# A change to a kernel

A Trainium2 kernel in raw Bass. Each change is traced through the code before it is run; then its result is given, and at the end why.

## The inputs

From the reference program:

~~~python
D_MODEL = 1024
BATCH = 1
SEQ = 256
DEPTH = 2
N_A = DEPTH // 2
N_B = DEPTH - N_A
H_A = 16
NOPE_A = 64
ROPE_A = 32
V_A = 64
Q_LORA = 768
KV_LORA = 256
WIDTH_A = H_A * V_A
QBLOCK = 128
H_B = 16
HD_B = 64
WIDTH_B = H_B * HD_B
MOBA_BLOCK = 256
MOBA_TOPK = 3
QCHUNK = 8
THETA = 10000.0
LN_EPS = 1e-5
RMS_EPS = 1e-6
ALPHA = (2 * DEPTH) ** 0.25
BETA = (8 * DEPTH) ** (-0.25)
DEPTH_2 = 1
EPS = 1e-6
GRID_W = 64
D_MIX = D_MODEL
GLA_HEADS = 4
GLA_DK = 64
GLA_DV = 128
GLA_KEY_WIDTH = GLA_HEADS * GLA_DK
GLA_WIDTH = GLA_HEADS * GLA_DV
GLA_GATE_RANK = 16
GLA_GATE_NORM = 16.0
GLA_CHUNK = 64
ATT_HEADS = 8
ATT_KV_HEADS = 2
ATT_HEAD_DIM = 64
ATT_WIDTH = ATT_HEADS * ATT_HEAD_DIM
ATT_KV_WIDTH = ATT_KV_HEADS * ATT_HEAD_DIM
Q_BLOCK = 128
ROPE_THETA = 10000.0
N_GROUPS = 8
EXPERTS_PER_GROUP = 8
N_EXPERTS = N_GROUPS * EXPERTS_PER_GROUP
TOP_K = 2
D_EXPERT = 512
MOE_BLOCK = 128
D_IN = 2336
_drawn_inputs = setup_inputs
def setup_inputs(seed=0):
    out = dict(first_inputs(seed))
    for name, value in second_inputs(seed + 1).items():
        if name != "x":
            out[name + "_2"] = value
    return out
def setup_inputs(seed=0):
    import zlib
    import numpy as np
    out = dict(_drawn_inputs(seed))
    spreads = {}
    factors = {'mla_q_norm': 8.0,
     'mla_kv_norm': 8.0,
     'gla_up_fwd_bias_2': 3.324,
     'gla_up_bwd_bias_2': 2.951,
     'gla_out_gain_2': 6.815,
     'q_norm_gain_2': 3.028,
     'k_norm_gain_2': 4.171,
     'att_out_gain_2': 3.177,
     'norm2_gain_2': 2.891,
     'b_group_2': 6.954,
     'b_expert_2': 8.0,
     'final_gain_2': 2.834}
    for name, (base, spread) in spreads.items():
        noise = np.random.default_rng([zlib.crc32(name.encode()), seed]).standard_normal(out[name].shape)
        drawn = base * np.exp(spread * noise) if base else spread * noise
        out[name] = __import__('jax').numpy.asarray(drawn.astype(out[name].dtype))
    for name, factor in factors.items():
        out[name] = (out[name] * factor).astype(out[name].dtype)
    return out
~~~

## The kernel

This version passes the check below. Parts that the changes do not touch are left out, as marked.

~~~python
from contextlib import ExitStack
import numpy as np
import concourse.bass as bass
from concourse import mybir
ALU = mybir.AluOpType
ACT = mybir.ActivationFunctionType
AX = mybir.AxisListType
F32 = mybir.dt.float32
F32R = mybir.dt.float32r
BF16 = mybir.dt.bfloat16
I32 = mybir.dt.int32
P = 128
D = 1024
SEQ = 256
TILES = SEQ // P
KD = D // P
# ... lines 17 to 31 left out
NG, EPG = 8, 8
NE = NG * EPG
FE = 512
SLOTS = 32
GROUP = 4
ROUNDS = NE // GROUP
PASSES = SEQ // SLOTS
BIG = 1e30
RING = 6
FRONT = 4
FRONT_SLOT = (4, 0, 2, 3)
SLOT = 4096
LAG = 2
BLOCKS = (
# ... lines 46 to 55 left out
JOBS = []
# ... lines 57 to 66 left out
JOB = {job: n for n, job in enumerate(JOBS)}
def block_of(job):
    name, b, _ = job
    first = min(i for i, x in enumerate(BLOCKS) if x[0] == name)
# ... lines 71 to 110 left out
    src, dst = i[:, None], i[None, :]
# ... lines 112 to 129 left out
    at, out = 0, {}
# ... lines 131 to 134 left out
def build(nc, t):
    where, const_cols = const_layout()
    with ExitStack() as ctx:
        def sb(name, shape, dt=F32):
            return ctx.enter_context(nc.sbuf_tensor(name, shape, dt))
        def sem(name):
            return ctx.enter_context(nc.semaphore(name))
        bank = [ctx.enter_context(nc.psum_tensor(f"bank{i}", [P, 512], F32)) for i in range(8)]
# ... lines 143 to 153 left out
        ring = sb("ring", [P, RING, SLOT])
        ring_lo = shared("ring_lo", [P, RING, SLOT], ring_at)
        consts = sb("consts", [P, const_cols])
        res = sb("res", [P, TILES, D])
# ... lines 158 to 162 left out
        spare = sb("spare", [P, 2, SLOT])
        def within_spare(name, shape, at, dt=F32):
# ... lines 165 to 179 left out
        early_down = nc.alloc_sbuf_tensor_at("early_down", [P, SLOT], F32, offset=val_at)
# ... lines 181 to 185 left out
        tmp = sb("tmp", [P, 2, 1024])
        small = sb("small", [P, 512])
# ... lines 188 to 194 left out
        router_b = sb("router_b", [P, NG + NE])
        pick_gain = sb("pick_gain", [P, KD])
        rank = sb("rank", [P, TILES, NE])
        gates = sb("gates", [P, TILES, NE])
        largest = sb("largest", [P, 1], I32)
        def const(name):
            a, n = where[name]
            return consts[:, a:a + n]
        ident = const("ident")
# ... lines 204 to 226 left out
        final_row = tmp[:, 1, :]
        extra = qk.rearrange("p (m n) -> p m n", m=2)
        picked = expert_area[:, 0:1024].rearrange("p (c s) -> p c s", c=KD)
        weighted = expert_area[:, 1280:1536].rearrange("p (t s) -> p t s", t=2)
        back = expert_area[:, 1536:1792]
        act_g = expert_area[:, 1792:1920]
        hidden = expert_area[:, 1920:2048]
        unused = consts[:, where["cum_fwd"][0]:where["iota"][0]]
        expert_out = unused[:, 0:1024]
        hidden_t = unused[:, 1024:1152]
# ... lines 237 to 239 left out
        top1, best1, top1_negative, top2, best2, ratio = (small[:, a:a + 2] for a in (168, 170, 172, 174, 176, 178))
        share, share1, share2 = (small[:, a:a + 2] for a in (180, 182, 184))
        logits = small[:, 0:2 * (NG + NE)].rearrange("p (t n) -> p t n", t=TILES)
        routing = tmp[:, 0, :].rearrange("p (t n) -> p t n", t=TILES)
# ... lines 244 to 255 stand in the diff
        ident_landed = sem("ident_landed")
        consts_landed = sem("consts_landed")
        gains_landed = sem("gains_landed")
        ln_landed = sem("ln_landed")
        row_landed = sem("row_landed")
# ... lines 261 to 267 left out
        proj_in_sbuf = sem("proj_in_sbuf")
# ... lines 269 to 308 left out
        routed_ready = sem("routed_ready")
        logits_in_psum = sem("logits_in_psum")
        mask_ready = sem("mask_ready")
        tops_ready = sem("tops_ready")
        gates_exp = sem("gates_exp")
        rank_moved = sem("rank_moved")
        ranks_in_psum = sem("ranks_in_psum")
        total_in_psum = sem("total_in_psum")
# ... lines 317 to 324 stand in the diff
        picked_in_psum = sem("picked_in_psum")
        picked_ready = sem("picked_ready")
        back_in_psum = sem("back_in_psum")
        back_ready = sem("back_ready")
        hidden_in_psum = sem("hidden_in_psum")
        silu_done = sem("silu_done")
        hidden_ready = sem("hidden_ready")
        hidden_t_in_psum = sem("hidden_t_in_psum")
        hidden_t_ready = sem("hidden_t_ready")
        down_in_psum = sem("down_in_psum")
        down_drained_act = sem("down_drained_act")
        down_drained_dve = sem("down_drained_dve")
        last_landed = [sem(f"last_landed{i}") for i in range(4)]
        last_weighted_ready = sem("last_weighted_ready")
        last_back_in_psum = sem("last_back_in_psum")
# ... lines 340 to 349 stand in the diff
        out_stored = sem("out_stored")
# ... lines 351 to 353 left out
        for name, n in (("x", 4), ("gains", 1), ("latents", 4), ("q_a", 8), ("k_a", 8), ("att_a", 32), ("o_a", 4),
                        ("x1", 4), ("k_b", 4), ("q_b", 4), ("att_b", 32), ("o_b", 4), ("u", 4),
# ... lines 356 to 361 stand in the diff
        OUT0 = {"a": 0, "b": 4, "g": 8}
# ... lines 363 to 401 left out
        def _(sp):
            sp.dma_start(consts[:, 0:P], t["consts"][:, 0:P]).then_inc(ident_landed, 16)
# ... lines 404 to 428 left out
            for b, (name, kc, first, n) in enumerate(BLOCKS):
# ... lines 430 to 435 left out
                dst = ring[:, slot_of(b), 0:kc * n].rearrange("p (c n) -> p c n", c=kc)
# ... lines 437 to 442 left out
            def gate_or_up(name, e, dst, signal):
                src = t[name][0, bass.ds(e, 1)].rearrange("e (p c) f -> p (e c f)", c=KD)
                sp.dma_start(dst, src).then_inc(signal, 16)
            def down(e, dst, signal):
                src = t["w_down_2"][0, bass.ds(e, 1)].rearrange("e (a p k) n -> p (e a) (k n)", a=2, k=2)
                sp.dma_start(dst.rearrange("p (a n) -> p a n", a=2), src).then_inc(signal, 16)
            def load_expert(e, parity, gate_up_free, down_free):
                gate_up_free()
                for k, name in enumerate(("w_gate_2", "w_up_2")):
                    gate_or_up(name, e, ring[:, 3 * parity + k, :], gate_up_landed[parity])
                down_free()
                down(e, ring[:, 5 - 3 * parity, :], down_landed[parity])
            def projected(name, b):
                sp.wait_ge(proj_in_psum, JOB[name, b, TILES - 1] + 1)
            def hidden_taken(count):
                return lambda: sp.wait_ge(hidden_in_psum, count)
            def down_taken(count):
                return lambda: sp.wait_ge(down_in_psum, count)
            def load_further_experts(first, rounds, before=0):
                with sp.Fori(0, rounds) as r:
                    for i in range(GROUP):
                        taken = before + first + GROUP * r + (GROUP - 1 + i)
                        load_expert(GROUP * r + (first + GROUP + i), i % 2, hidden_taken(taken), down_taken(taken))
            def load_last_expert():
                e = NE - 1
                gate_up = ring[:, 3:5, :].rearrange("p m (c f) -> p m c f", c=KD)
                hidden_taken(e - 1)()
                src = t["w_gate_2"][0, e].rearrange("(p c) f -> p c f", c=KD)
                sp.dma_start(gate_up[:, 0], src).then_inc(last_landed[0], 16)
                src = t["w_up_2"][0, e].rearrange("(p c) f -> p c f", c=KD)
                for half in range(2):
                    at = slice(4 * half, 4 * half + 4)
                    sp.dma_start(gate_up[:, 1, at], src[:, at]).then_inc(last_landed[half], 16)
                down_taken(e - 1)()
                src = t["w_down_2"][0, e].rearrange("(a p k) n -> a p (k n)", a=2, k=2)
                for half in range(2):
                    sp.dma_start(ring[:, 2, 2048 * half:2048 * half + 2048], src[half]).then_inc(
                        last_landed[2 + half], 16)
            def load_first_experts():
# ... lines 482 to 487 left out
                sp.wait_ge(decay_in_psum, 2)
                sp.wait_ge(gqa_ready, 2)
                gate_or_up("w_up_2", 3, spare[:, 1, :], first_gate_up_landed[3])
                sp.wait_ge(gla_summed, 2)
                down(2, early_down[:], first_down_landed[2])
                gate_or_up("w_up_2", 1, extra[:, 1, :], first_gate_up_landed[1])
                sp.wait_ge(scores_in_psum, UNIT0["g"] + UNITS_G)
                gate_or_up("w_gate_2", 1, extra[:, 0, :], first_gate_up_landed[1])
                sp.wait_ge(gla_gated, 2)
                sp.wait_ge(out_in_psum, OUT0["g"] + TILES)
                gate_or_up("w_gate_2", 3, spare[:, 0, :], first_gate_up_landed[3])
                projected("w_out_2", 0)
# ... lines 500 to 522 stand in the diff
            load_last_expert()
            sp.wait_ge(routing_ready, 1)
            most = sp.value_load(largest[0:1, 0:1], min_val=0, max_val=SEQ)
            with sp.If(most > SLOTS):
# ... lines 527 to 530 left out
            for n in range(4):
                tile, half = n // 2, slice(512 * (n % 2), 512 * (n % 2) + 512)
                sp.wait_ge(out_ready, n + 1)
                sp.dma_start(t["out"][0, tile * P:(tile + 1) * P, half], wide[:, tile, half]).then_inc(out_stored, 16)
            sp.wait_ge(out_stored, 16 * 4)
        @block.gpsimd
        def _(pool):
# ... lines 538 to 553 left out
            def zero_other_heads():
                pool.wait_ge(proj_in_psum, JOB["moba_w_in", 0, 1] + 1)
# ... lines 556 to 572 left out
        def _(act):
# ... lines 574 to 587 left out
            def load_row(dst, src, signal):
                act.dma_start(dst, src.rearrange("(a n) -> a n", a=1).to_broadcast([P, src.shape[0]])).then_inc(
                    signal, 16)
# ... lines 591 to 600 left out
            def link(ins):
                chain[0] += 1
                ins.then_inc(act_chain, 1)
                act.wait_ge(act_chain, chain[0])
# ... lines 605 to 763 left out
            act.wait_ge(proj_in_sbuf, JOB["moba_w_o", 1, 1] + 1)
# ... lines 765 to 772 left out
            for tile in range(TILES):
# ... lines 774 to 777 left out
                nc.scalar.activation(log, log, ACT.Ln, bias=const("ones")[:, 0:1]).then_inc(decay_log, 1)
            for tile in range(TILES):
# ... lines 780 to 782 left out
                nc.scalar.mul(gla_qk[:, tile, GW:512], src[:, GW:512], norm1(tile)).then_inc(proj_in_sbuf, 1)
            for tile in range(TILES):
# ... lines 785 to 797 left out
                nc.scalar.mul(val[:, tile, 0:512], src[:], norm1(tile)).then_inc(proj_in_sbuf, 1)
                if tile == 0:
                    split_hi(block_of(("w_in_2", 4, 0)), 0)
            for tile in range(TILES):
                src = start_job(("w_in_2", 4, tile))
                nc.scalar.activation(gate[:, tile, 0:512], src[:], ACT.Silu, scale=norm1(tile)).then_inc(
                    proj_in_sbuf, 1)
            nc.scalar.activation(small[:, 194:195], const("ones")[:, 0:1], ACT.Exp)
            for tile in range(TILES):
                act.wait_ge(gla_intra, tile + 1)
                nc.scalar.copy(wide[:, tile, 0:512], proj_bank[tile][:]).then_inc(gla_copied, 1)
# ... lines 809 to 815 stand in the diff
                n, a, _ = RSQRT[f"norm2t{tile}"]
                act.wait_ge(rsqrt_done, n + 1)
                nc.scalar.mul(routed[:, tile].rearrange("p c k -> p k c"),
                              res[:, tile, :].rearrange("p (k c) -> p k c", c=KD), rstd[:, a:a + 1]).then_inc(
                    routed_ready, 1)
            for tile in range(TILES):
                act.wait_ge(tops_ready, tile + 1)
                nc.scalar.activation(g_exp[:, tile, :], logits[:, tile, 0:NG], ACT.Exp,
                                     bias=g_negative[:, tile:tile + 1], accum_out=g_sum[:, tile:tile + 1])
                nc.scalar.activation(ratio[:, tile:tile + 1], top2[:, tile:tile + 1], ACT.Exp,
# ... lines 826 to 837 stand in the diff
                        silu_gate(base + r, i)
                        drain_down(base + r, i)
# ... lines 840 to 855 stand in the diff
                                            accum_out=small[:, 144 + half:145 + half])
            last.then_inc(final_squared, 1)
        @block.vector
        def _(dve):
            chain = [0]
            def link(ins):
                chain[0] += 1
                ins.then_inc(dve_chain, 1)
                dve.wait_ge(dve_chain, chain[0])
# ... lines 865 to 874 left out
            def drain(dst, gain=None, rows=P, width=512):
# ... lines 876 to 948 left out
            for k in range(2):
# ... lines 950 to 952 left out
                for tile in range(TILES):
# ... lines 954 to 956 left out
                    for x in range(2):
                        dst = rope_g[:, 2 * k + 1, at].rearrange("p (d two) -> p d two", two=2)[:, :, x]
# ... lines 959 to 1229 left out
            for n, (way, step) in enumerate(KV_ORDER):
                chunk = step if way == 0 else NCHUNK - 1 - step
                src = sum_bank[n % 4][:].rearrange("p (a e) -> p a e", a=2)
                dst = state_of(way, step)
# ... lines 1234 to 1244 left out
            for tile in range(TILES):
                for way in range(2):
                    mask = const("cum_fwd" if way == 0 else "cum_bwd")[:, P:2 * P].bitcast(I32)
                    for odd in range(2):
# ... lines 1249 to 1251 left out
                        dst = masked[:, way, :].rearrange("p (a o s) -> p a o s", a=2, o=2)[:, :, odd, :]
# ... lines 1253 to 1280 left out
            def add_output(tile, half):
                n = JOB["w_out_2", half, tile]
                at = slice(512 * half, 512 * half + 512)
                dve.wait_ge(proj_in_psum, n + 1)
                nc.vector.tensor_tensor(res[:, tile, at], res[:, tile, at], proj_bank[n % 2][:], ALU.add).then_inc(
# ... lines 1286 to 1292 left out
            def descending(n):
                return const("desc")[:, NE - n:NE]
            def choose(tile):
                at = slice(tile, tile + 1)
                g, e = logits[:, tile, 0:NG], logits[:, tile, NG:]
                r = rsqrt(f"norm2t{tile}")
                dve.wait_ge(logits_in_psum, tile + 1)
                link(nc.vector.scalar_tensor_tensor(logits[:, tile, :], logit_bank[tile][:, 0:NG + NE], r, router_b[:],
                                                    ALU.mult, ALU.add))
                link(nc.vector.tensor_reduce(g_top[:, at], g, AX.X, ALU.max))
                link(nc.vector.scalar_tensor_tensor(g_work[:, tile, :], g, g_top[:, at], descending(NG), ALU.is_equal,
                                                    ALU.mult))
                link(nc.vector.tensor_reduce(g_best[:, at], g_work[:, tile, :], AX.X, ALU.max))
                link(nc.vector.tensor_scalar(g_low[:, tile, :], g_work[:, tile, :], g_best[:, at], BIG, ALU.is_equal,
# ... lines 1307 to 1320 left out
                nc.vector.scalar_tensor_tensor(chosen[:, tile, :], work2[:, tile, :], best2[:, at], hot1[:, tile, :],
                                               ALU.is_equal, ALU.add).then_inc(mask_ready, 1)
                nc.vector.tensor_scalar(g_negative[:, at], g_top[:, at], -1.0, None, ALU.mult)
                nc.vector.tensor_scalar(top1_negative[:, at], top1[:, at], -1.0, None, ALU.mult).then_inc(tops_ready, 1)
# ... lines 1325 to 1331 stand in the diff
                    const("iota").rearrange("p (e s) -> p e s", e=1).to_broadcast([P, GROUP, SLOTS]),
                    rank[:, tile, bass.ds(GROUP * r, GROUP)].rearrange("p (e s) -> p e s", s=1).to_broadcast(
                        [P, GROUP, SLOTS]), ALU.is_equal).then_inc(onehot_ready, 1)
# ... lines 1335 to 1353 left out
            def weights(r, n):
                dve.wait_ge(onehot_ready, 3 * n + 2)
# ... lines 1356 to 1361 left out
                last.then_inc(onehot_ready, 1)
            def take_picked(n):
                for half in range(2):
                    dve.wait_ge(picked_in_psum, 2 * n + (half + 1))
                    gains = pick_gain[:, 4 * half:4 * half + 4].rearrange("p (c a) -> p c a", a=1)
                    nc.vector.tensor_tensor(picked[:, 4 * half:4 * half + 4, :],
                                            bank[half][:].rearrange("p (c s) -> p c s", c=4),
# ... lines 1369 to 1386 stand in the diff
                    dve.wait_ge(onehot_ready, 3 * n + 3)
                    onehots(r + 1)
                take_back(n)
# ... lines 1390 to 1400 stand in the diff
                for tile in range(TILES):
                    last = nc.vector.tensor_copy(
                        last_weighted[:, tile, :].rearrange("p (j s) -> p j s", j=4),
# ... lines 1404 to 1407 left out
                for i in range(GROUP):
# ... lines 1409 to 1421 stand in the diff
            link(nc.vector.reciprocal(share1, share))
# ... lines 1423 to 1427 left out
            link(last)
# ... lines 1429 to 1456 stand in the diff
            for half in range(2):
                last = nc.vector.bn_stats(stats[:, half, :], final_sum[1][half][:])
# ... lines 1459 to 1474 left out
        def _(pe):
# ... lines 1476 to 1488 left out
            def project(job, between=()):
                n = JOB[job]
                name, part, tile = job
# ... lines 1492 to 1502 left out
                first = 6 if name == "mla_w_ukv" else 0
# ... lines 1504 to 1509 left out
            def project_piece(job, piece, chunks=range(4)):
# ... lines 1511 to 1514 left out
                dst = proj_bank[n % 2][:, 0:BLOCKS[b][3]]
# ... lines 1516 to 1535 left out
            def attention(kind, units, depth, scores, values, beside):
                def score(u):
                    h, tile = unit_of(kind, u)
                    keys = keys_of(kind, tile)
                    dst = score_bank_of(kind, u)
# ... lines 1541 to 1773 left out
            for tile in range(TILES):
# ... lines 1775 to 1793 left out
                pe.wait_ge(proj_in_sbuf, JOB["w_in_2", 4, tile] + 1)
# ... lines 1795 to 1816 left out
            def stream_transposed(tile, half):
                pe.wait_ge(proj_in_sbuf, JOB["w_out_2", half, tile] + 1)
# ... lines 1819 to 1832 left out
            project(("w_out_2", 0, 1), {2: lambda: (stream_transposed(0, 0), stream_transposed(0, 1)),
# ... lines 1834 to 1842 stand in the diff
                for c in range(KD):
                    last = nc.tensor.matmul(bank[c // 4][:, P * (c % 4):P * (c % 4) + P], routed[:, tile, c, :],
                                            onehot[:, tile, :], start=(tile == 0 and c % 4 == 0), stop=(tile == TILES - 1),
                                            skip_group_check=True)
                    if c % 4 == 3 and tile == TILES - 1:
                        last.then_inc(picked_in_psum, 1)
# ... lines 1849 to 1864 stand in the diff
                    for tile in range(TILES):
                        last = nc.tensor.matmul(bank[c // 4][:, P * (c % 4):P * (c % 4) + P],
# ... lines 1867 to 1869 left out
                        last.then_inc(picked_in_psum, 1)
# ... lines 1871 to 1955 stand in the diff
                rows = slice(0, SLOTS * (GROUP - 1))
# ... lines 1957 to 1964 stand in the diff
                for half in range(2):
                    pe.wait_ge(last_landed[half], 16 * (2 - half))
                    gate_and_up(i, ring[:, 3:5, :], range(4 * half, 4 * half + 4))
# ... lines 1968 to 1971 left out
                pe.wait_ge(last_back_ready, 1)
                down_drained(x + 1)
                for turn in range(2):
                    for tile, j in ((0, turn), (0, 2 + turn), (1, 1 - turn), (1, 3 - turn)):
                        rows = slice(SLOTS * j, SLOTS * j + SLOTS)
                        last = nc.tensor.matmul(final_sum[tile][j // 2][:, 256 * (j % 2):256 * (j % 2) + 256],
                                                last_back[rows, P * tile:P * tile + P], last_out[rows, :],
                                                start=False, stop=(turn == 1), skip_group_check=True)
                        if turn and j >= 2:
                            last.then_inc(final_in_psum, 1)
# ... lines 1982 to 2005 stand in the diff
    nc = bacc.Bacc("TRN2", target_bir_lowering=False, num_devices=1,
# ... lines 2007 to 2014 left out
~~~

## The check

Each version is built for the chip and then run in the instruction-level simulator with its race detector on. The run must end, and the outputs must be finite and agree with the reference within bounds. A version can fail by a data race, a semaphore race, a deadlock, NaN or inf, wrong values, a read of memory that it has not written, or a refusal by the build. The simulator fills memory that was never written with NaN and refuses most reads of bytes that still belong to an earlier tile.

## Change 1, to the kernel above

~~~diff
--- before.py
+++ after.py
@@ -244,12 +244,17 @@
         g_work, g_low = routing[:, :, 0:NG], routing[:, :, NG:2 * NG]
         work1, hot1, second, work2, chosen, part2 = (routing[:, :, a:a + NE] for a in (16, 80, 144, 208, 272, 336))
         q_scale = small[:, 192:194]
-        logit_bank, rank_bank = bank[4:6], bank[6:8]
+        logit_bank = bank[6:8]
+        ranks_in = [bank[6][:, P:P + NE], bank[2][:, 0:NE]]
+        counts_in = bank[2][:, P:P + NE]
         routed = wide.rearrange("p t (c k) -> p t c k", c=KD)
         last_weighted = tmp[:, 0, 0:2 * P].rearrange("p (t s) -> p t s", t=TILES)
         last_back = tmp[:, 0, 2 * P:4 * P]
         last_out = onehot.rearrange("p t s -> p (t s)")
-        final_sum = [[bank[0], bank[1]], [bank[5], bank[6]]]
+        final_sum = [[bank[4], bank[5]], [bank[6], bank[7]]]
+        hidden_in, hidden_t_in = bank[2][:, 0:2 * P], bank[2][:, 2 * P:3 * P]
+        back_in, down_in = bank[3][:, 0:2 * P], bank[3][:, 2 * P:4 * P]
+        late_down = [tmp[:, 1, :], res[:, 1, :], tmp[:, 0, :], res[:, 0, :]]
         x_landed = [sem(f"x_landed{i}") for i in range(2)]
         x_hi_drained = sem("x_hi_drained")
         quarter_landed = [sem(f"quarter_landed{i}") for i in range(3)]
@@ -317,8 +322,9 @@
         routing_ready = sem("routing_ready")
         first_gate_up_landed = [sem(f"first_gate_up_landed{i}") for i in range(GROUP)]
         first_down_landed = [sem(f"first_down_landed{i}") for i in range(GROUP)]
-        first_half_used = sem("first_half_used")
-        restart_landed = sem("restart_landed")
+        first_part_used = sem("first_part_used")
+        second_gate_up_landed = [sem(f"second_gate_up_landed{i}") for i in range(GROUP)]
+        second_down_landed = [sem(f"second_down_landed{i}") for i in range(GROUP)]
         gate_up_landed = [sem(f"gate_up_landed{i}") for i in range(2)]
         down_landed = [sem(f"down_landed{i}") for i in range(2)]
         onehot_ready = sem("onehot_ready")
@@ -340,10 +346,10 @@
         last_back_ready = sem("last_back_ready")
         final_begun = sem("final_begun")
         final_in_psum = sem("final_in_psum")
-        final_kept = sem("final_kept")
         final_squared = sem("final_squared")
         sum_in_psum = sem("sum_in_psum")
-        sum_added = sem("sum_added")
+        res_kept = sem("res_kept")
+        gates_ready = sem("gates_ready")
         act_chain = sem("act_chain")
         dve_chain = sem("dve_chain")
         out_ready = sem("out_ready")
@@ -356,6 +362,7 @@
                         ("z", 2), ("gla", 2), ("gqa_q", 2), ("gqa_k", 2), ("att_g", 16), ("mixed", 4), ("routed", 4)):
             TR[name] = count
             count += n
+        ALL_SUMS = 4 * (ROUNDS * PASSES - 1)
         UNITS_A = UNITS_B = H * TILES
         UNITS_G = QH * TILES
         UNIT0 = {"a": 0, "b": UNITS_A, "g": UNITS_A + UNITS_B}
@@ -500,23 +507,46 @@
                 gate_or_up("w_gate_2", 2, ring[:, 3, :], first_gate_up_landed[2])
                 projected("w_out_2", 1)
                 gate_or_up("w_up_2", 2, ring[:, 4, :], first_gate_up_landed[2])
+                src = t["w_down_2"][0, 3].rearrange("(a p k) n -> a k p n", a=2, k=2)
+                for n in range(4):
+                    if n == 1:
+                        sp.wait_ge(res_kept, 2)
+                    if n == 2:
+                        sp.wait_ge(gates_ready, 1)
+                    if n == 3:
+                        sp.wait_ge(res_kept, 4)
+                    sp.dma_start(late_down[n], src[n // 2, n % 2]).then_inc(first_down_landed[3], 16)
             load_first_experts()
-            sp.wait_ge(first_half_used, 1)
-            for half in range(2):
-                if half:
+            for part in range(4):
+                if part < 3:
+                    sp.wait_ge(first_part_used, part + 1)
+                else:
                     hidden_taken(1)()
-                at = slice(2048 * half, 2048 * half + 2048)
+                at = slice(1024 * part, 1024 * part + 1024)
                 for k, name in enumerate(("w_gate_2", "w_up_2")):
                     sp.dma_start(ring[:, k, at], t[name][0, 4].rearrange("(p c) f -> p (c f)", c=KD)[:, at]).then_inc(
-                        gate_up_landed[0] if half else restart_landed, 16)
+                        second_gate_up_landed[0], 16)
             down_taken(1)()
-            down(3, ring[:, 2, :], first_down_landed[3])
+            down(5, ring[:, 2, :], second_down_landed[1])
+            hidden_taken(2)()
+            for k, name in enumerate(("w_gate_2", "w_up_2")):
+                gate_or_up(name, 6, extra[:, k, :], second_gate_up_landed[2])
             down_taken(2)()
-            down(4, ring[:, 5, :], down_landed[0])
-            load_expert(5, 1, hidden_taken(3), down_taken(4))
-            for e in (6, 7):
+            down(4, ring[:, 5, :], second_down_landed[0])
+            hidden_taken(3)()
+            for k, name in enumerate(("w_gate_2", "w_up_2")):
+                gate_or_up(name, 5, ring[:, 3 + k, :], second_gate_up_landed[1])
+            down_taken(3)()
+            down(6, early_down[:], second_down_landed[2])
+            hidden_taken(4)()
+            for k, name in enumerate(("w_gate_2", "w_up_2")):
+                gate_or_up(name, 7, spare[:, k, :], second_gate_up_landed[3])
+            down_taken(6)()
+            down(7, ring[:, 2, :], second_down_landed[3])
+            load_expert(8, 0, hidden_taken(5), down_taken(5))
+            for e in range(9, 3 * GROUP):
                 load_expert(e, e % 2, hidden_taken(e - 1), down_taken(e - 1))
-            load_further_experts(GROUP, ROUNDS - 3)
+            load_further_experts(2 * GROUP, ROUNDS - 4)
             for i in range(GROUP - 1):
                 e = NE - GROUP + i
                 load_expert(e, i % 2, hidden_taken(e - 1), down_taken(e - 1))
@@ -809,7 +839,6 @@
             softmax_units("g", UNITS_G)
             head_squares(UNITS_G)
             act.wait_ge(gla_gated, 2)
-            load_row(final_row, t["final_gain_2"], row_landed)
             for tile in range(TILES):
                 act.wait_ge(proj_in_sbuf, JOB["w_out_2", 1, tile] + 1)
                 squares(res[:, tile, :], 186 + tile, unused).then_inc(sumsq_done, 1)
@@ -826,12 +855,12 @@
                                      bias=top1_negative[:, tile:tile + 1]).then_inc(gates_exp, 1)
             def silu_gate(n, i):
                 act.wait_ge(hidden_in_psum, GROUP * n + (i + 1))
-                nc.scalar.activation(act_g, bank[2][:, 0:P], ACT.Silu).then_inc(silu_done, 1)
+                nc.scalar.activation(act_g, hidden_in[:, 0:P], ACT.Silu).then_inc(silu_done, 1)
             def drain_down(n, i):
                 act.wait_ge(down_in_psum, GROUP * n + (i + 1))
-                nc.scalar.copy(expert_out[SLOTS * i:SLOTS * i + SLOTS, 0:256], bank[4][0:32, 0:256])
+                nc.scalar.copy(expert_out[SLOTS * i:SLOTS * i + SLOTS, 0:256], down_in[0:32, :])
                 nc.scalar.copy(expert_out[SLOTS * i:SLOTS * i + SLOTS, 256:512],
-                               bank[4][32:64, 0:256]).then_inc(down_drained_act, 1)
+                               down_in[32:64, :]).then_inc(down_drained_act, 1)
             def expert_rounds(rounds, base):
                 with act.Fori(0, rounds) as r:
                     for i in range(GROUP):
@@ -840,16 +869,17 @@
             act.wait_ge(routing_ready, 1)
             most = act.value_load(largest[0:1, 0:1], min_val=0, max_val=SEQ)
             expert_rounds(ROUNDS - 1, 0)
+            load_row(final_row, t["final_gain_2"], row_landed)
             for i in range(GROUP - 1):
                 silu_gate(ROUNDS - 1, i)
                 drain_down(ROUNDS - 1, i)
             silu_gate(ROUNDS - 1, GROUP - 1)
             act.wait_ge(down_in_psum, NE)
-            nc.scalar.copy(last_out[0:64, :], bank[4][0:64, 0:256]).then_inc(down_drained_act, 1)
+            nc.scalar.copy(last_out[0:64, :], down_in[0:64, :]).then_inc(down_drained_act, 1)
             with act.If(most > SLOTS):
                 with act.Fori(1, PASSES) as p:
                     expert_rounds(ROUNDS, ROUNDS * p)
-                act.wait_ge(final_in_psum, TILES + 1)
+                act.wait_ge(sum_in_psum, ALL_SUMS)
             act.wait_ge(final_in_psum, 1)
             for half in range(2):
                 last = nc.scalar.activation(expert_area[:, 512 * half:512 * half + 512], final_sum[0][half][:], ACT.Square,
@@ -1325,7 +1355,7 @@
             def ranked(tile):
                 dve.wait_ge(ranks_in_psum, tile + 1)
                 dve.wait_ge(mask_ready, tile + 1)
-                link(nc.vector.tensor_tensor(rank[:, tile, :], rank_bank[tile][:, 0:NE], chosen[:, tile, :], ALU.mult))
+                link(nc.vector.tensor_tensor(rank[:, tile, :], ranks_in[tile], chosen[:, tile, :], ALU.mult))
             def onehot_of(r, tile):
                 nc.vector.tensor_tensor(
                     onehot[:, tile, :].rearrange("p (e s) -> p e s", e=GROUP),
@@ -1369,18 +1399,18 @@
                                             gains.to_broadcast([P, 4, P]), ALU.mult).then_inc(picked_ready, 1)
             def take_back(n):
                 dve.wait_ge(back_in_psum, n + 1)
-                nc.vector.tensor_copy(back, bank[3][:, 0:256]).then_inc(back_ready, 1)
+                nc.vector.tensor_copy(back, back_in).then_inc(back_ready, 1)
             def hidden_of(x):
                 dve.wait_ge(silu_done, x + 1)
-                nc.vector.tensor_tensor(hidden, act_g, bank[2][:, P:2 * P], ALU.mult).then_inc(hidden_ready, 1)
+                nc.vector.tensor_tensor(hidden, act_g, hidden_in[:, P:2 * P], ALU.mult).then_inc(hidden_ready, 1)
                 dve.wait_ge(hidden_t_in_psum, x + 1)
-                nc.vector.tensor_copy(hidden_t, bank[3][:, 256:384]).then_inc(hidden_t_ready, 1)
+                nc.vector.tensor_copy(hidden_t, hidden_t_in).then_inc(hidden_t_ready, 1)
             def drain_down(n, i):
                 dve.wait_ge(down_in_psum, GROUP * n + i + 1)
-                nc.vector.tensor_copy(expert_out[SLOTS * i:SLOTS * i + SLOTS, 512:768], bank[4][64:96, 0:256])
+                nc.vector.tensor_copy(expert_out[SLOTS * i:SLOTS * i + SLOTS, 512:768], down_in[64:96, :])
                 nc.vector.tensor_copy(expert_out[SLOTS * i:SLOTS * i + SLOTS, 768:1024],
-                                      bank[4][96:128, 0:256]).then_inc(down_drained_dve, 1)
-            def expert_round(r, n, skipped=0, following=True):
+                                      down_in[96:128, :]).then_inc(down_drained_dve, 1)
+            def expert_round(r, n, following=True):
                 weights(r, n)
                 take_picked(n)
                 if following:
@@ -1390,11 +1420,6 @@
                 for i in range(GROUP):
                     hidden_of(GROUP * n + i)
                     drain_down(n, i)
-                for k in range(4):
-                    tile, half = k // 2, k % 2
-                    dve.wait_ge(sum_in_psum, 4 * n + (k + 1 - skipped))
-                    dst = res[:, tile, 512 * half:512 * half + 512]
-                    nc.vector.tensor_tensor(dst, dst, bank[5 + k % 3][:], ALU.add).then_inc(sum_added, 1)
             def last_round(n):
                 weights(n, n)
                 dve.wait_ge(onehot_ready, 3 * n + 3)
@@ -1409,13 +1434,13 @@
                     hidden_of(GROUP * n + i)
                     if i == 0:
                         dve.wait_ge(last_back_in_psum, 1)
-                        nc.vector.tensor_copy(last_back, bank[7][:, 0:256]).then_inc(last_back_ready, 1)
+                        nc.vector.tensor_copy(last_back, bank[0][:, 0:256]).then_inc(last_back_ready, 1)
                     if i < GROUP - 1:
                         drain_down(n, i)
                 dve.wait_ge(down_in_psum, GROUP * n + GROUP)
-                nc.vector.tensor_copy(last_out[64:P, :], bank[4][64:P, 0:256]).then_inc(down_drained_dve, 1)
+                nc.vector.tensor_copy(last_out[64:P, :], down_in[64:P, :]).then_inc(down_drained_dve, 1)
             dve.wait_ge(total_in_psum, 1)
-            link(nc.vector.tensor_reduce(small[:, 190:191], logit_bank[1][:, P:P + NE], AX.X, ALU.max))
+            link(nc.vector.tensor_reduce(small[:, 190:191], counts_in, AX.X, ALU.max))
             nc.vector.tensor_copy(largest[:], small[:, 190:191]).then_inc(routing_ready, 1)
             dve.wait_ge(gates_exp, 2)
             link(nc.vector.scalar_tensor_tensor(share, ratio, 1.0, g_sum, ALU.add, ALU.mult))
@@ -1429,28 +1454,24 @@
             for tile in range(TILES):
                 last = nc.vector.scalar_tensor_tensor(gates[:, tile, :], hot1[:, tile, :], share1[:, tile:tile + 1],
                                                       part2[:, tile, :], ALU.mult, ALU.add)
-            link(last)
+            last.then_inc(gates_ready, 1)
+            dve.wait_ge(gates_ready, 1)
             with dve.Fori(0, ROUNDS - 1) as r:
                 expert_round(r, r)
             dve.wait_ge(routing_ready, 1)
             most = dve.value_load(largest[0:1, 0:1], min_val=0, max_val=SEQ)
             last_round(ROUNDS - 1)
             with dve.If(most > SLOTS):
-                for tile in range(TILES):
-                    dve.wait_ge(final_in_psum, tile + 1)
-                    for half in range(2):
-                        nc.vector.tensor_copy(res[:, tile, 512 * half:512 * half + 512],
-                                              final_sum[tile][half][:]).then_inc(final_kept, 1)
-                dve.wait_ge(final_kept, 4)
+                dve.wait_ge(final_in_psum, TILES)
                 with dve.Fori(1, PASSES) as p:
                     dve.wait_ge(onehot_ready, 3 * ROUNDS * p)
                     nc.vector.tensor_scalar(rank[:], rank[:], -float(SLOTS), None, ALU.add).then_inc(rank_moved, 1)
                     dve.wait_ge(rank_moved, p)
                     onehots(0)
                     with dve.Fori(0, ROUNDS - 1) as r:
-                        expert_round(r, ROUNDS * p + r, 4)
-                    expert_round(ROUNDS - 1, ROUNDS * p + (ROUNDS - 1), 4, False)
-                dve.wait_ge(final_in_psum, 2 * TILES)
+                        expert_round(r, ROUNDS * p + r)
+                    expert_round(ROUNDS - 1, ROUNDS * p + (ROUNDS - 1), False)
+                dve.wait_ge(sum_in_psum, ALL_SUMS)
             stats = small[:, 128:140].rearrange("p (c s) -> p c s", c=2)
             dve.wait_ge(row_landed, 16)
             dve.wait_ge(final_in_psum, 2)
@@ -1834,9 +1855,13 @@
                                         6: lambda: router(0, range(KD))})
             def rank_first():
                 pe.wait_ge(mask_ready, 1)
-                nc.tensor.matmul(rank_bank[0][:, 0:NE], const("tri"), chosen[:, 0, :], start=True, stop=True).then_inc(
+                nc.tensor.matmul(ranks_in[0], const("tri"), chosen[:, 0, :], start=True, stop=True).then_inc(
                     ranks_in_psum, 1)
-                nc.tensor.matmul(rank_bank[1][:, 0:NE], const("ones"), chosen[:, 0, :], start=True, stop=False)
+            def keep_residual(tile, half):
+                if half == 0:
+                    pe.wait_ge(proj_in_sbuf, JOB["w_out_2", 1, tile] + 1)
+                nc.tensor.matmul(final_sum[tile][half][:], ident, res[:, tile, 512 * half:512 * half + 512],
+                                 start=True, stop=False, skip_group_check=True).then_inc(res_kept, 1)
             def pick_first(tile):
                 pe.wait_ge(onehot_ready, tile + 1)
                 pe.wait_ge(routed_ready, tile + 1)
@@ -1849,16 +1874,22 @@
             project(("w_out_2", 1, 1), {6: lambda: stream_transposed(1, 0), 7: rank_first})
             router(1, range(4))
             stream_transposed(1, 1)
+            keep_residual(0, 0)
             router(1, range(4, KD))
             pe.wait_ge(proj_in_sbuf, JOB["w_out_2", 1, 1] + 1)
             pick_first(0)
+            nc.tensor.matmul(ranks_in[1], const("ones"), chosen[:, 0, :], start=True, stop=False, skip_group_check=True)
+            keep_residual(0, 1)
+            pe.wait_ge(onehot_ready, 1)
+            keep_residual(1, 0)
             pe.wait_ge(mask_ready, 2)
-            nc.tensor.matmul(rank_bank[1][:, 0:NE], const("tri"), chosen[:, 1, :], start=False, stop=True).then_inc(
-                ranks_in_psum, 1)
-            for tile in range(TILES):
-                last = nc.tensor.matmul(logit_bank[1][:, P:P + NE], const("ones"), chosen[:, tile, :], start=(tile == 0),
-                                        stop=(tile == 1))
+            nc.tensor.matmul(ranks_in[1], const("tri"), chosen[:, 1, :], start=False, stop=True,
+                             skip_group_check=True).then_inc(ranks_in_psum, 1)
+            for tile in range(TILES):
+                last = nc.tensor.matmul(counts_in, const("ones"), chosen[:, tile, :], start=False, stop=(tile == 1),
+                                        skip_group_check=True)
             last.then_inc(total_in_psum, 1)
+            keep_residual(1, 1)
             def pick_tokens(n):
                 pe.wait_ge(onehot_ready, 3 * n + 2)
                 for c in range(KD):
@@ -1871,85 +1902,96 @@
             def turn_weights(n):
                 pe.wait_ge(onehot_ready, 3 * n + 3)
                 for tile in range(TILES):
-                    last = nc.tensor.transpose(bank[3][:, P * tile:P * tile + P], weighted[:, tile, :], ident)
+                    last = nc.tensor.transpose(back_in[:, P * tile:P * tile + P], weighted[:, tile, :], ident)
                 last.then_inc(back_in_psum, 1)
-            def gate_and_up(i, gate_up, chunks, restart=False):
+            def gate_and_up(i, gate_up, chunks, released=False):
                 both = gate_up.rearrange("p m (c a q k) -> p m c a k q", c=KD, a=2, k=2)
                 for c in chunks:
                     for j in range(4):
-                        last = nc.tensor.matmul(bank[2][SLOTS * j:SLOTS * j + SLOTS, 0:256],
+                        last = nc.tensor.matmul(hidden_in[SLOTS * j:SLOTS * j + SLOTS, :],
                                                 picked[:, c, SLOTS * i:SLOTS * i + SLOTS],
                                                 both[:, :, c, j // 2, j % 2, :], start=(c == 0),
                                                 stop=(c == KD - 1))
-                if c == KD - 1:
-                    last.then_inc(hidden_in_psum, 1)
-                elif restart:
-                    last.then_inc(first_half_used, 1)
+                    if c == KD - 1:
+                        last.then_inc(hidden_in_psum, 1)
+                    elif released and c % 2:
+                        last.then_inc(first_part_used, 1)
             def transpose_hidden(x):
                 pe.wait_ge(hidden_ready, x + 1)
-                nc.tensor.transpose(bank[3][:, 256:384], hidden, ident).then_inc(hidden_t_in_psum, 1)
+                nc.tensor.transpose(hidden_t_in, hidden, ident).then_inc(hidden_t_in_psum, 1)
                 pe.wait_ge(hidden_t_ready, x + 1)
             def down(down_w, chunks):
-                w = down_w.rearrange("p (k d) -> p k d", k=4)
+                w = down_w if isinstance(down_w, list) else [down_w[:, D * k:D * k + D] for k in range(4)]
                 for k in chunks:
                     for j in range(4):
-                        last = nc.tensor.matmul(bank[4][SLOTS * j:SLOTS * j + SLOTS, 0:256],
+                        last = nc.tensor.matmul(down_in[SLOTS * j:SLOTS * j + SLOTS, :],
                                                 hidden_t[:, SLOTS * k:SLOTS * k + SLOTS],
-                                                w[:, k, 256 * j:256 * j + 256], start=(k == 0), stop=(k == 3))
+                                                w[k][:, 256 * j:256 * j + 256], start=(k == 0), stop=(k == 3))
                 if k == 3:
                     last.then_inc(down_in_psum, 1)
             def down_drained(x):
                 pe.wait_ge(down_drained_act, x)
                 pe.wait_ge(down_drained_dve, x)
-            def expert(n, i, first=False, unsignalled=0):
+            def gate_up_of(n, i):
+                if n == 0:
+                    return (ring[:, 0:2, :], extra, ring[:, 3:5, :], spare)[i]
+                if n == 1 and i >= 2:
+                    return (extra, spare)[i - 2]
+                return ring[:, 3 * (i % 2):3 * (i % 2) + 2, :]
+            def down_of(n, i):
+                if n == 0:
+                    return (ring[:, 2, :], ring[:, 5, :], early_down, late_down)[i]
+                if n == 1 and i == 2:
+                    return early_down
+                return ring[:, 5 - 3 * (i % 2), :]
+            def expert(n, i, fixed=None, unsignalled=0):
                 x = GROUP * n + i
-                gate_up, down_w = ring[:, 3 * (i % 2):3 * (i % 2) + 2, :], ring[:, 5 - 3 * (i % 2), :]
-                if first:
-                    gate_up = (ring[:, 0:2, :], extra, ring[:, 3:5, :], spare)[i]
-                    down_w = (ring[:, 2, :], ring[:, 5, :], early_down, ring[:, 2, :])[i]
-                if first:
+                gate_up, down_w = gate_up_of(fixed, i), down_of(fixed, i)
+                if fixed == 0:
                     pe.wait_ge(first_gate_up_landed[i], 32)
+                elif fixed == 1:
+                    pe.wait_ge(second_gate_up_landed[i], 32 if i else 128)
                 else:
-                    pe.wait_ge(gate_up_landed[i % 2], 64 * (n - 1) + (32 * (i // 2) + 32 - 32 * unsignalled * (i % 2)))
+                    pe.wait_ge(gate_up_landed[i % 2], 64 * (n - 2) + (32 * (i // 2) + 32 - 32 * unsignalled * (i % 2)))
                 if i == 0:
                     for half in range(2):
                         pe.wait_ge(picked_ready, 2 * n + half + 1)
-                        gate_and_up(i, gate_up, range(4 * half, 4 * half + 4), first and half == 0)
+                        gate_and_up(i, gate_up, range(4 * half, 4 * half + 4), fixed == 0)
                     turn_weights(n)
                 else:
                     gate_and_up(i, gate_up, range(KD))
                 transpose_hidden(x)
-                if first:
-                    pe.wait_ge(first_down_landed[i], 16)
+                if fixed == 0:
+                    pe.wait_ge(first_down_landed[i], 64 if i == 3 else 16)
+                elif fixed == 1:
+                    pe.wait_ge(second_down_landed[i], 16)
                 else:
-                    pe.wait_ge(down_landed[i % 2], 32 * (n - 1) + (16 * (i // 2) + 16 - 16 * unsignalled * (i % 2)))
+                    pe.wait_ge(down_landed[i % 2], 32 * (n - 2) + (16 * (i // 2) + 16 - 16 * unsignalled * (i % 2)))
                 if i:
                     down_drained(x)
                 down(down_w, range(4))
-            def expert_round(n, first=False, unsignalled=0):
-                if first:
+            def expert_round(n, fixed=None, unsignalled=0):
+                if fixed == 0:
                     pick_first(1)
                 else:
                     pick_tokens(n)
                 for i in range(GROUP):
-                    expert(n, i, first, unsignalled)
+                    expert(n, i, fixed, unsignalled)
                 pe.wait_ge(back_ready, n + 1)
                 down_drained(GROUP * n + GROUP)
                 for k in range(4):
                     tile, half = k // 2, k % 2
-                    if k == 3:
-                        pe.wait_ge(sum_added, 4 * n + (1 - 4 * unsignalled))
-                    nc.tensor.matmul(bank[5 + k % 3][:], back[:, P * tile:P * tile + P],
-                                     expert_out[:, 512 * half:512 * half + 512], start=True,
-                                     stop=True).then_inc(sum_in_psum, 1)
+                    nc.tensor.matmul(final_sum[tile][half][:], back[:, P * tile:P * tile + P],
+                                     expert_out[:, 512 * half:512 * half + 512], start=False, stop=False,
+                                     skip_group_check=True).then_inc(sum_in_psum, 1)
             def last_round(n):
                 pick_tokens(n)
+                expert(n, 0)
                 pe.wait_ge(last_weighted_ready, 1)
-                pe.wait_ge(sum_added, 4 * n)
                 for tile in range(TILES):
-                    last = nc.tensor.transpose(bank[7][:, P * tile:P * tile + P], last_weighted[:, tile, :], ident)
+                    last = nc.tensor.transpose(bank[0][:, P * tile:P * tile + P], last_weighted[:, tile, :], ident)
                 last.then_inc(last_back_in_psum, 1)
-                for i in range(GROUP - 1):
+                for i in range(1, GROUP - 1):
                     expert(n, i)
                 pe.wait_ge(back_ready, n + 1)
                 down_drained(GROUP * n + GROUP - 1)
@@ -1957,8 +1999,6 @@
                 for tile in range(TILES):
                     for half in range(2):
                         at = slice(512 * half, 512 * half + 512)
-                        nc.tensor.matmul(final_sum[tile][half][:], ident, res[:, tile, at], start=True, stop=False,
-                                         skip_group_check=True)
                         nc.tensor.matmul(final_sum[tile][half][:], back[rows, P * tile:P * tile + P],
                                          expert_out[rows, at], start=False, stop=False, skip_group_check=True)
                 i, x = GROUP - 1, GROUP * n + GROUP - 1
@@ -1982,24 +2022,17 @@
                     if turn == 0:
                         last.then_inc(final_begun, 1)
                         pe.wait_ge(final_begun, 1)
-            expert_round(0, first=True)
-            pe.wait_ge(restart_landed, 32)
+            for n in range(2):
+                expert_round(n, fixed=n)
             pe.wait_ge(routing_ready, 1)
             most = pe.value_load(largest[0:1, 0:1], min_val=0, max_val=SEQ)
-            with pe.Fori(1, ROUNDS - 1) as r:
+            with pe.Fori(2, ROUNDS - 1) as r:
                 expert_round(r)
             last_round(ROUNDS - 1)
             with pe.If(most > SLOTS):
-                pe.wait_ge(final_kept, 4)
                 with pe.Fori(1, PASSES) as p:
                     with pe.Fori(0, ROUNDS) as r:
                         expert_round(ROUNDS * p + r, unsignalled=1)
-                pe.wait_ge(sum_added, 4 * (ROUNDS * PASSES - 1))
-                for tile in range(TILES):
-                    for half in range(2):
-                        last = nc.tensor.matmul(final_sum[tile][half][:], ident, res[:, tile, 512 * half:512 * half + 512],
-                                                start=True, stop=True)
-                    last.then_inc(final_in_psum, 1)
 def kernel(**inputs):
     import concourse.bacc as bacc
     from concourse.bass_utils import run_bass_kernel_spmd as run
~~~

### Trace

1. Hunks in order.
- Names: logits move to banks 6 and 7. `ranks_in` is bank 6 columns 128:192 and bank 2 columns 0:64; `counts_in` is bank 2 columns 128:192. `final_sum` becomes banks 4, 5 / 6, 7. Hidden work shares bank 2, back and down share bank 3. `late_down` is `[tmp 1, res 1, tmp 0, res 0]`.
- Semaphores: `first_part_used`, `second_*_landed`, `res_kept`, `gates_ready` arrive; `first_half_used`, `restart_landed`, `final_kept`, `sum_added` go.
- `ALL_SUMS` = 4 * (16 * 8 - 1) = 508.
- SP: four late DMAs for expert 3's down weights, then a new schedule for experts 4 to 11.
- ACT: `final_row` loads after the rounds; bank names change.
- DVE: rank and count reads move, the residual adds go, `gates_ready` is signalled.
- PE: `keep_residual` puts `res` into banks 4 to 7, rounds add with `start=False`, rounds 0 and 1 have fixed buffers, the last transposes use bank 0.

2. Logit and rank banks. `rank_first` writes bank 6 after `pe.wait_ge(mask_ready, 1)`. `choose(0)` read bank 6 before that increment, with a chain wait after the read. `keep_residual(1, 0)` overwrites bank 6 after `pe.wait_ge(onehot_ready, 1)`. The first onehot uses `rank[:, 0]`, whose producer `ranked` is linked, so bank 6 has been read by then. `keep_residual(1, 1)` writes bank 7 after `mask_ready` 2, behind the read of tile 1's logits. Banks 6 and 7 close on those waits.

3. Bank 2 counts. Does a count with `start=False` add to stale data? `ranks_in[1]` starts with `start=True`, which clears the written bits of the whole 2 KiB bank on all four quadrants, as the Trainium skill's PSUM page states. The first count matmul overwrites columns 128:192, the second adds. The values close.
Does DVE read bank 2 while PE writes it? The `tri` matmul increments `ranks_in_psum` to 2, and PE then issues two matmuls into `counts_in` in the same bank with no wait. Of PE's signals, `ranked(1)` waits only for `ranks_in_psum` 2, and it reads `ranks_in[1]`. Before the change these were banks 7 and 5. The same PSUM page says that a TensorE write and a VectorE read of one bank and quadrant at once collide, whatever the columns. The call of `ranked(1)` is left out, so whether it stands before or after the wait on `total_in_psum` is not shown. This stays a possible conflict.

4. Late down weights. The issue order on SP is:
- n=0: `tmp[:, 1, :]`, no added wait.
- n=1: `sp.wait_ge(res_kept, 2)`, then a write of `late_down[1]`, which is `res[:, 1, :]`.
- n=2: `gates_ready` 1, then `tmp[:, 0, :]`.
- n=3: `res_kept` 4, then `res[:, 0, :]`.
PE issues `keep_residual(0, 0)`, `(0, 1)`, `(1, 0)`, `(1, 1)`, each with `.then_inc(res_kept, 1)`. So value 1 is tile 0 half 0, value 2 is tile 0 half 1, value 3 is tile 1 half 0 and value 4 is tile 1 half 1.

5. Is `res[:, 1, :]` free at `res_kept` 2? Value 2 says only that both halves of tile 0 have been read. `keep_residual(1, 0)` reads `res[:, 1, 0:512]` after `pe.wait_ge(onehot_ready, 1)`, and `keep_residual(1, 1)` reads `res[:, 1, 512:1024]` after `mask_ready` 2, the tile 1 rank matmul and two count matmuls. Neither waits on the DMA: the first wait on `first_down_landed[3]` is in expert 3, far later. SP in turn waits for neither read. The DMA of `w_down_2[0, 3]` may therefore overwrite tile 1's residual before PE copies it into banks 6 and 7.

6. Does some other wait of SP order them? The waits before n=1 are those of the loads ahead, the last printed being `projected("w_out_2", 1)`, which concerns a projection already in PSUM. All of them precede `res_kept` 2 in SP's stream. A `res_kept` value of 2 comes from the matmul of `keep_residual(0, 1)`; matmuls complete in program order, so it cannot carry the completion of the later `(1, 0)` or `(1, 1)`. No edge exists for either read.
ACT's `nc.scalar.mul(routed[:, tile]...)` also reads `res[:, 1, :]`. PE reaches value 2 through `pick_first(0)`, which waits `routed_ready` 1 only, so that read is not ordered before the DMA either.
The n=3 write of `res[:, 0, :]` has a wait for value 4, more than tile 0 needs. The waits match the opposite order of the two `res` entries.

7. `tmp[:, 0, :]` at n=2. `gates_ready` follows the last DVE use of `hot1` and `part2`; it also lies behind `total_in_psum`, so PE has read `chosen`, and behind `gates_exp` 2. This closes.

8. Expert schedule by buffer. Ring 0, 1: expert 4's quarters 0 to 2 wait `first_part_used` 1 to 3, from chunks c = 1, 3, 5, and quarter 3 waits hidden 1; eight DMAs give 128, the value PE expects. Expert 6's gate and up enter `extra` after hidden 2, expert 5's ring 3, 4 after hidden 3, expert 7's `spare` after hidden 4. Down: ring 2 after down 1, ring 5 after 2, `early_down` after 3, ring 2 again after 6, when expert 5 has used it. Expert 8 takes ring 0, 1 after hidden 5 and ring 5 after down 5. The loop starts at e = 12 with taken = 11; its last trip r = 11, i = 3 gives e = 59 with taken = 58. Experts 60 to 63 follow. PE at n=2, i=0 expects 64 * 0 + 32, met by expert 8. The counts close.

9. Shared banks 2 and 3. `transpose_hidden` waits `hidden_ready`, so both readers of `hidden_in` have finished, and the next gate matmuls follow `hidden_t_ready`. `take_back` reads bank 3 before DVE reaches `hidden_of`, and PE's down matmuls wait for `hidden_t_ready`. `turn_weights` of round n+1 follows `down_drained(4n+4)`. `bank[0]` in the last round is written after expert 0, hence after `picked_ready`. These close.

10. Sums. Banks 4 to 7 are started once by `keep_residual` and then receive only `start=False` matmuls, so accumulation is sound if `res` is intact. The overflow branch gives 4 * 15 signals in pass 0 and 4 * 16 * 7 after it: 60 + 448 = 508, equal to `ALL_SUMS`.

11. Ranking. The overwrite of `res[:, 1, :]` is missing its ordering edge on every schedule, and it comes before the routed rounds. The bank 2 overlap is possible and of the same class. Wrong values would follow if the DMA landed first, but the race detector meets the unordered accesses regardless. The forecast is a data race between SP's second late-down DMA and the reads of tile 1's residual.

Verdict before the run: it fails with a data race (chance of passing: 4 in 100).

### Result

The version failed with a data race.

~~~text
RaceCondition: Single-core race (core 0)
WRITE(res) without proper synchronization with prior op READ(res) which is PE instruction #1910, but this WRITE is only synchronized with PE instructions through #1909. The current op is SDMA packets on HWDGE queue of SP (qSPDynamicHW) engines 0,1,2,3,4,5,6,7,8,9,10,11,12,13,14,15 (#64 on engine 0).
Prior Instruction I-5288 :  PE Matmult wait:S[proj_in_sbuf]>=64 out=[dt.float32@bank6_set:[[512, 128], [1, 512]]] in=[dt.float32@res_set+1024:[[2048, 128], [1, 512]], dt.float32@consts_set:[[2016, 128], [1, 128]]] start_tensor_calc=True stop_tensor_calc=False tile_size=(128, 128) tile_position=(0, 0)  update:S[res_kept]++1
Current Instruction I-171 :  SP DMACopy wait:S[res_kept]>=2 out=[dt.float32@res_set+1024:[[2048, 128], [1, 1024]]] in=[dt.float32@in_w_down_2_set+1573888:[[2048, 128], [1, 1024]]] queue=qSPDynamicHW mode=Copy oob_is_err=True cce_op=AluOpType.bypass single_packet=False ant_dge_precooked=True  update:S[first_down_landed3]+=16
  Fi
~~~

## Trying a fix

Steps 4 to 6 found it. Prior PE #1910 reads `res_set+1024` into bank 6: `keep_residual(1, 0)`. DMA I-171, expert 3's second chunk, is ordered only through PE #1909. Exchanging the two `res` entries also puts ACT's tile 1 read behind `gates_ready`; raising the count would not.

~~~diff
--- before.py
+++ after.py
@@ -255,5 +255,5 @@
         hidden_in, hidden_t_in = bank[2][:, 0:2 * P], bank[2][:, 2 * P:3 * P]
         back_in, down_in = bank[3][:, 0:2 * P], bank[3][:, 2 * P:4 * P]
-        late_down = [tmp[:, 1, :], res[:, 1, :], tmp[:, 0, :], res[:, 0, :]]
+        late_down = [tmp[:, 1, :], res[:, 0, :], tmp[:, 0, :], res[:, 1, :]]
         x_landed = [sem(f"x_landed{i}") for i in range(2)]
         x_hi_drained = sem("x_hi_drained")
~~~

`res_kept` 2 now covers both PE reads of tile 0, with ACT's read behind `routed_ready` 1. Tile 1 is written after `res_kept` 4 and `gates_ready`, which follows `gates_exp` 2 and hence ACT's two `routed` products. Chunk n still lands where `down` reads chunk n, and no count or space changes. The remaining risk is the bank 2 overlap of the count matmuls with `ranked(1)`, or another race that the first stop hid. A pass is likelier. Chance of passing: 85 in 100.

The patched version failed with a data race.

~~~text
PsumBankConflict: PSUM bank conflict (core 0): DVE READ(bank2) and the earlier PE WRITE(bank2) both use PSUM bank 2, partitions 0-31, and nothing orders them: the earlier instruction is PE instruction #1913 and engine DVE is only synchronized with PE instructions through #1911. Two engines may not access one 2048-byte PSUM bank within the same 32-partition quadrant at the same time, reads included and whether or not their bytes overlap (here partitions 0-127 on PE and 0-127 on DVE): the bank is one single-ported RAM per partition and the hardware does not arbitrate. On trn2 the NEFF runs to completion and NRT reports TRAINIUM_NC_ERROR_TYPE_PSUM_COLLISION (NRT_EXEC_COMPLETED_WITH_ERR, code 1004), a colliding read can return corrupted data and a colliding Activation or DVE write is mostly dropped; measured for every pairing of a PE write, an Activation read or write and a DVE read or write in one block, clean across quadrants and across banks. Order the two with a semaphore wait, or put them on different banks. (neuron-cc's scheduler fences such pairs, in a pass concourse does not run;
~~~

### A second try, on top of the first

The `res` race no longer shows; the bank conflict left open in step 3 does. By the printed order, PE #1910 was `keep_residual(1, 0)`, so #1911 is the `tri` matmul that raises `ranks_in_psum` to 2, and #1912 and #1913 write `counts_in`. DVE is ordered through #1911 only, which fits the read of `ranks_in[1]` in `ranked(1)`. The change set this off by putting ranks and counts in bank 2, formerly banks 7 and 5. The message is cut after its advice, which names a semaphore wait or different banks. Here the read can be made to follow #1913. A wait on `total_in_psum` in `ranked(1)` supplies that and keeps the bank plan; a new bank would need its earlier and later users checked. The other printed sharers of banks 2 and 3 are ordered or use different quadrants.

~~~diff
--- before.py
+++ after.py
@@ -1355,4 +1355,6 @@
             def ranked(tile):
                 dve.wait_ge(ranks_in_psum, tile + 1)
+                if tile == 1:
+                    dve.wait_ge(total_in_psum, 1)
                 dve.wait_ge(mask_ready, tile + 1)
                 link(nc.vector.tensor_tensor(rank[:, tile, :], ranks_in[tile], chosen[:, tile, :], ALU.mult))
~~~

The last count matmul raises `total_in_psum`, so DVE reads bank 2 after #1913. PE's next printed write there is `gate_and_up`, behind `picked_ready`, which DVE signals after both bank 2 reads. No deadlock should arise: the counts wait only for `mask_ready` 2, set by `choose(1)`, and `ranked(1)` needs that already. The later wait for the same value is harmless. A further race or wrong value in the rounds may still be hidden, but the traced counts close. Chance of passing: 86 in 100.

The patched version passed the check.

The pass confirms that both orders hold in the simulator; the patched version was not run on a chip. The patch cures both faults and keeps the fixed buffers and the bank plan. It gives up the overlap of tile 1's rank product with the two count matmuls. The later DVE wait on `total_in_psum` now adds no order. The call of `ranked(1)` is left out, so its place before that wait was inferred from the message. The second try said that the counts wait only for `mask_ready` 2; earlier waits in PE's stream, such as `onehot_ready` 1, stand before them too, but those also precede the `tri` matmul for which `ranked(1)` already waited. The printed lines show no other place to mend.

## Why change 1 failed

Two rules decide the case. A write must be ordered after every earlier read of its slice, on every engine that reads it; the code and the first message show one such order missing. The skill's in-order matmul completion makes `res_kept` reliable, but only backwards. Before the change no such load existed: expert 3's down weights went to `ring[:, 2, :]` after `down_taken(1)()`.

The second rule is the PSUM page's: a TensorE write and a VectorE read of one bank and quadrant need an order, even on disjoint columns. A semaphore raised by one matmul says nothing of later matmuls into that bank. Before the change, separate banks for tile 1's ranks and the counts protected the read.

A chip is exposed too, since no semaphore holds the DMA back until tile 1's residual has been read. `keep_residual(1, 0)` follows closely and may win. `keep_residual(1, 1)` first waits for `mask_ready` 2, so weights could replace the residual before it is read (not run).

The trace in hindsight. The forecast was right. Steps 4 and 5 decided it. Recounted: 128, the last loop trip at expert 59 with 58 taken, and 60 + 448 = 508 all hold.

Step 6's second fault, ACT's read of tile 1, was not named by a run. In the patched version that read lies behind `gates_exp` 2 and so behind `gates_ready`, which SP waits for before it overwrites tile 1.

Step 3 left the bank 2 overlap open because the call of `ranked(1)` is left out. The run of the first try showed it to be real: it was a second fault, hidden by the stop at the first.

To carry over. When a buffer is reused behind a shared counter, write down which reader raises each value and match it to the slice that each DMA overwrites. Then check that readers on other engines have their own order. When two results move into one PSUM bank, check that the signal for the first also follows the writes of the second, or that those writes wait for the reads of the first.
